# A change to a kernel

A Trainium2 kernel in Tile for eight cores. Each change is traced through the code before it is run; then its result is given, and at the end why.

## The inputs

From the reference program:

~~~python
D_MODEL = 1024
BATCH = 1
SEQ = 1024
DEPTH = 2
GRID_W = 64
EPS = 1e-6
ROPE_THETA = 10000.0
Q_BLOCK = 128
MLA_HEADS = 6
MLA_NOPE = 64
MLA_ROPE = 32
MLA_V = 64
MLA_QK = MLA_NOPE + MLA_ROPE
Q_LORA = 256
KV_LORA = 128
MLA_WIDTH = MLA_HEADS * MLA_V
NA_HEADS = 6
NA_DIM = 64
NA_WIDTH = NA_HEADS * NA_DIM
NA_KR_MAX = 8
NA_KC = 16
DIFF_HEADS = 4
DIFF_QK = 32
DIFF_V = 2 * DIFF_QK
DIFF_WIDTH = DIFF_HEADS * DIFF_V
MIX_WIDTH = MLA_WIDTH + NA_WIDTH + DIFF_WIDTH
IN_SIZES = (Q_LORA, KV_LORA, MLA_ROPE, 3 * NA_WIDTH, 3 * DIFF_WIDTH, MLA_WIDTH, NA_WIDTH, DIFF_WIDTH)
N_IN = sum(IN_SIZES)
IN_SPLITS = tuple(sum(IN_SIZES[:i + 1]) for i in range(len(IN_SIZES) - 1))
kernel_name = "hybrid_mla_natten_diff_encoder"
_drawn_inputs = setup_float32
def setup_float32(seed: int = 0) -> dict:
    key = jax.random.key(0)
    ks = jax.random.split(key, 24)
    f32 = jnp.float32
    L = DEPTH
    def nrm(k, shape, s):
        return jax.random.normal(k, shape, f32) * s
    def gain(k, shape):
        return 1.0 + 0.05 * jax.random.normal(k, shape, f32)
    return {
        "x": jax.random.normal(ks[0], (BATCH, SEQ, D_MODEL), f32),
        "c": jax.random.normal(ks[1], (BATCH, D_MODEL), f32),
        "ada_w": nrm(ks[2], (L, D_MODEL, 3 * D_MODEL), 0.5 * D_MODEL ** -0.5),
        "ada_b": nrm(ks[3], (L, 3 * D_MODEL), 0.02),
        "norm_g": gain(ks[4], (L, D_MODEL)),
        "w_in": nrm(ks[5], (L, D_MODEL, N_IN), D_MODEL ** -0.5),
        "q_lat_g": gain(ks[6], (L, Q_LORA)),
        "w_uq": nrm(ks[7], (L, Q_LORA, MLA_HEADS * MLA_QK), Q_LORA ** -0.5),
        "kv_lat_g": gain(ks[8], (L, KV_LORA)),
        "w_ukv": nrm(ks[9], (L, KV_LORA, MLA_HEADS * (MLA_NOPE + MLA_V)), KV_LORA ** -0.5),
        "mla_q_g": gain(ks[10], (L, MLA_QK)),
        "mla_k_g": gain(ks[11], (L, MLA_QK)),
        "na_q_g": gain(ks[12], (L, NA_DIM)),
        "na_k_g": gain(ks[13], (L, NA_DIM)),
        "na_rpb": nrm(ks[14], (L, NA_HEADS, 2 * NA_KR_MAX - 1, 2 * NA_KC - 1), 0.1),
        "diff_q_g": gain(ks[15], (L, DIFF_QK)),
        "diff_k_g": gain(ks[16], (L, DIFF_QK)),
        "lam_q1": nrm(ks[17], (L, DIFF_QK), 0.1),
        "lam_k1": nrm(ks[18], (L, DIFF_QK), 0.1),
        "lam_q2": nrm(ks[19], (L, DIFF_QK), 0.1),
        "lam_k2": nrm(ks[20], (L, DIFF_QK), 0.1),
        "subln_g": gain(ks[21], (L, DIFF_V)),
        "w_out": nrm(ks[22], (L, MIX_WIDTH, D_MODEL), MIX_WIDTH ** -0.5),
    }
def setup_float32(seed=0):
    import zlib
    import numpy as np
    out = dict(_drawn_inputs(seed))
    spreads = {}
    factors = {'ada_b': 4.734,
     'norm_g': 7.898,
     'q_lat_g': 8.0,
     'w_uq': 4.107,
     'kv_lat_g': 8.0,
     'mla_q_g': 8.0,
     'mla_k_g': 8.0,
     'na_q_g': 8.0,
     'na_k_g': 8.0,
     'na_rpb': 8.0,
     'diff_q_g': 8.0,
     'diff_k_g': 8.0,
     'lam_q1': 8.0,
     'lam_k1': 8.0,
     'lam_q2': 8.0,
     'lam_k2': 8.0,
     'subln_g': 8.0}
    for name, (base, spread) in spreads.items():
        noise = np.random.default_rng([zlib.crc32(name.encode()), seed]).standard_normal(out[name].shape)
        drawn = base * np.exp(spread * noise) if base else spread * noise
        out[name] = __import__('jax').numpy.asarray(drawn.astype(out[name].dtype))
    for name, factor in factors.items():
        out[name] = (out[name] * factor).astype(out[name].dtype)
    return out
def setup_inputs():
    return {k: jnp.asarray(v).astype(jnp.bfloat16) for k, v in setup_float32(0).items()}
~~~

## The kernel

This version passes the check below. Parts that the changes do not touch are left out, as marked.

~~~python
import math
import ml_dtypes
import numpy as np
import concourse.bass as bass
from concourse import mybir
from concourse.expressions import smax, smin
F32 = mybir.dt.float32
F16 = mybir.dt.float16
BF = mybir.dt.bfloat16
AF = mybir.ActivationFunctionType
ALU = mybir.AluOpType
AX = mybir.AxisListType
ET = mybir.EngineType
EPS = 1e-6
GROUP = [list(range(8))]
def input_shard_spec():
    a = ("core_a", "core_b", "hbm")
    return {"x": (None, a, None), "ada_w": (None, None, a), "ada_b": (None, a)}
def _mask_table():
    m = np.full((8, 128, 5, 128), -1e30, np.float32)
    p = np.arange(128)
    for c in range(8):
# ... lines 23 to 52 left out
def kernel(tc, ins, outs):
    nc = tc.nc
    out = outs[0]
    V, A, G, PE, SP = nc.vector, nc.scalar, nc.gpsimd, nc.tensor, nc.sync
# ... lines 57 to 65 left out
    rp_d = [nc.dram_tensor(f"rpad{l}", [94, 127], BF) for l in range(2)]
    scr_d = nc.dram_tensor("scratch", [4, 8], F16)
    gn_d = nc.dram_tensor("gath_na", [8, 128, 1158], F16)
# ... lines 69 to 74 left out
    with st:
        cp = st.enter_context(tc.tile_pool(name="const", bufs=1))
        wk = st.enter_context(tc.tile_pool(name="work", bufs=1))
        gp = st.enter_context(tc.tile_pool(name="gath", bufs=1))
        ps = st.enter_context(tc.psum_pool(name="ps", bufs=1))
        st.enter_context(tc.manual_schedule(engines={ET.SP, ET.PE}))
        def pS(shape=(128, 512), dt=F32, name="pS"):
            return ps.tile(list(shape), dt, name=name, tag="s", bufs=3)
        def pT(shape=(128, 512), dt=F32, name="pT"):
            return ps.tile(list(shape), dt, name=name, tag="t", bufs=3)
        def small(shape, dt=F32, name="sm"):
            return ps.tile(list(shape), dt, name=name, tag="sm", bufs=2)
        def tl(shape, dt=F32, name="t", tag=None, bufs=1):
            return wk.tile(list(shape), dt, name=name, tag=tag or name, bufs=bufs)
        def bc(ap, shape):
            return ap.broadcast_to(list(shape))
        mt = cp.tile([128, 8, 98], F16, name="mt")
        V.memset(mt[:], 0.0)
        mTn = [cp.tile([128, 128], F16, name=f"mTn{i}") for i in range(3)]
        for t in mTn:
            V.memset(t[:], 0.0)
        gd = gp.tile([128, 8, 1284], F16, name="gd")
        gm = gp.tile([128, 8, 1926], F16, name="gm")
        sd = gp.tile([128, 1284], F16, name="sd")
        sm_ = gp.tile([128, 1926], F16, name="sm_")
        sn = gp.tile([128, 1158], F16, name="sn")
# ... lines 101 to 105 left out
        for v_ in (sd_v, sm_v, sn_v):
            V.memset(v_[:, :, 64:65], 1.0)
        vrow = cp.tile([22, 128], BF, name="vrow")
        A.dma_start(vrow[0:8, :], ins["c"][0].rearrange("(k p) -> k p", p=128))
        identb = cp.tile([128, 128], BF, name="identb")
        SP.dma_start(identb[:], identb_d[:, :])
        A.dma_start(vrow[8:14, :], ins["ada_b"].rearrange("l (k p) -> (l k) p", p=128))
        x_tok = cp.tile([128, 1024], BF, name="x_tok")
        SP.dma_start(x_tok[:], ins["x"][0])
        A.dma_start(vrow[14:22, :], ins["norm_g"][0].rearrange("(k p) -> k p", p=128))
        def load_ada(l):
            t = tl([128, 8, 384], BF, name=f"ada{l}", tag="wD" if l == 0 else "wA")
            SP.dma_start(t[:], ins["ada_w"][l].rearrange("(k p) n -> p k n", p=128))
            return t
        ada = {0: load_ada(0)}
        sel = cp.tile([6, 384], F16, name="sel")
        SP.dma_start(sel[:], sel_d[:, :])
        ident16 = cp.tile([128, 128], F16, name="ident16")
        SP.dma_start(ident16[:], ident16_d[:, :])
        ident32 = cp.tile([128, 128], F32, name="ident32")
        SP.dma_start(ident32[:], ident_d[:, :])
        WG = {"A": (1824, 2336), "B": (0, 416), "C": (800, 1568), "D": (416, 800), "E": (1568, 1824), "F": (2336, 3360)}
        def load_w(l, g):
            a, b = WG[g]
            t = tl([128, 8, b - a], BF, name=f"w{g}{l}", tag=f"w{g}")
            src = ins["w_in"][l].rearrange("(k p) n -> p k n", p=128)[:, :, a:b]
            if b - a > 512:
                m = (b - a) // 2
                SP.dma_start(t[:, :, 0:m], src[:, :, 0:m])
                SP.dma_start(t[:, :, m:], src[:, :, m:])
            else:
                SP.dma_start(t[:], src)
            return t
        def load_wout(l):
            t = tl([128, 8, 1024], BF, name=f"wout{l}", tag="wF")
            src = ins["w_out"][l].rearrange("(k p) n -> p k n", p=128)
            SP.dma_start(t[:, 4:8], src[:, 4:8])
            SP.dma_start(t[:, 0:4], src[:, 0:4])
            return t
        def load_lat(l):
            ukv = tl([128, 768], BF, name=f"ukv{l}", tag="ukv")
            SP.dma_start(ukv[:], ins["w_ukv"][l])
            uq = tl([128, 2, 576], BF, name=f"uq{l}", tag="uq")
            SP.dma_start(uq[:], ins["w_uq"][l].rearrange("(k p) n -> p k n", p=128))
            return uq, ukv
# ... lines 151 to 153 left out
        rope = cp.tile([128, 64], F32, name="rope")
        G.dma_start(rope[:], rope_d[bass.ds(pid * 128, 128), :])
        for nm in ("diff_k_g", "mla_k_g", "diff_q_g", "mla_q_g", "na_k_g", "na_q_g"):
            n = ins[nm].shape[-1]
            G.dma_start(grow[0:1, :, go[nm]:go[nm] + n], ins[nm].rearrange("(a l) n -> a l n", a=1))
        W = {0: {}, 1: {}}
        ng = {}
        W[0]["A"] = load_w(0, "A")
        W[0]["E"] = load_w(0, "E")
        onesb = cp.tile([1, 128], BF, name="onesb")
        V.memset(onesb[:], 1.0)
        eps = cp.tile([128, 1], F32, name="eps")
        V.memset(eps[:], EPS)
        sixty = cp.tile([128, 1], F32, name="sixty")
# ... lines 168 to 170 left out
        vec = cp.tile([128, 22], F32, name="vec")
        V.tensor_copy(vec[:], pv_[:])
        sc = cp.tile([128, 8], F32, name="sc")
        sc2 = cp.tile([128, 8, 2], F16, name="sc2")
        A.activation(sc[:], vec[:, 0:8], AF.Exp, scale=-1.0)
        V.tensor_scalar(sc[:], sc[:], 1e30, 1.0, ALU.min, ALU.add)
        V.reciprocal(sc[:], sc[:])
        V.tensor_tensor(sc[:], sc[:], vec[:, 0:8], ALU.mult)
        V.tensor_copy(sc2[:, :, 0], sc[:])
        V.tensor_tensor(sc2[:, :, 1], sc[:], sc2[:, :, 0], ALU.subtract)
        modg = {}
        def mod_vec(l):
            pm = small([128, 3, 2], name="pmod")
            for q in range(3):
                for k in range(8):
                    PE.matmul(pm[:, q, :], ada[l][:, k, q * 128:(q + 1) * 128], sc2[:, k, :], start=(k == 0), stop=(k == 7))
            mc = tl([128, 3], name="mc")
            V.tensor_tensor(mc[:], pm[:, :, 0], vec[:, 8 + 3 * l:11 + 3 * l], ALU.add)
            V.tensor_tensor(mc[:], mc[:], pm[:, :, 1], ALU.add)
            m2 = tl([128, 3, 2], F16, name="m2")
            V.tensor_copy(m2[:, :, 0], mc[:])
            V.tensor_tensor(m2[:, :, 1], mc[:], m2[:, :, 0], ALU.subtract)
            pmt = small([6, 128], F16, name="pmodT")
            PE.transpose(pmt[:], m2[:].rearrange("p q t -> p (q t)"), ident16[:])
            modr = tl([6, 128], F16, name="modr")
            V.tensor_copy(modr[:], pmt[:])
            return modr
        def mod_send(l, modr):
            modg[l] = tl([6, 8, 128], F16, name=f"modg{l}", tag="modg")
            with tc.collective(replica_groups=GROUP, shared_outs=[modg[l][:]], sems=1) as c_:
                inc = c_.remote_dma_broadcast_einops(modg[l][:], modr[:], remote_sem=c_.sems[0], repeat="R p f -> S p R f")
                c_.wait_inc(c_.sems[0], inc, acquire=[modg[l][:]])
        def mod_bc(dst, l, which, half):
            for i in range(4):
                r_, q = divmod(8 * which + 4 * half + i, 3)
                PE.matmul(dst[:, i * 128:(i + 1) * 128], sel[:, q * 128:(q + 1) * 128], modg[l][:, r_, :], start=True, stop=True)
        def rstd(ss, name, bias=None):
            n = ss.shape[-1]
            r = tl([128, n], name=name, tag="rs", bufs=6)
            A.activation(r[:], ss, AF.Ln, bias=eps[:] if bias is None else bias)
            A.activation(r[:], r[:], AF.Exp, scale=-0.5)
            return r
        def w4(name):
            return tl([128, 1024], name=name, tag="w4", bufs=2)
        junk = tl([128, 1024], BF, name="junk", tag="hlT")
# ... lines 216 to 228 left out
        gb, RT, neglam = {}, {}, {}
        lam_init = [0.8 - 0.6 * math.exp(-0.3 * l) for l in range(2)]
        def gains(l):
            g_ = cp.tile([128, 576], BF, name=f"gb{l}")
            pg = small([128, 512], name="pg")
            PE.matmul(pg[:, 0:384], onesb[:], grow[0:1, l, 0:384], start=True, stop=True)
            (V.tensor_copy if l == 0 else A.copy)(g_[:, 0:384], pg[:, 0:384])
            gb[l] = g_
            RT[l] = {}
        def table(l, nm, eng):
            o = {"dk": 352, "dq": 320, "mk": 160, "mq": 64}[nm]
            g_ = gb[l]
            c_ = cp.tile([128, 64], F32, name=f"rt_{nm}{l}")
            eng.tensor_tensor(c_[:, 0:32], g_[:, o:o + 32], rope[:, 0:32], ALU.mult)
            eng.tensor_tensor(c_[:, 32:48], g_[:, o + 16:o + 32], rope[:, 32:48], ALU.mult)
            eng.tensor_tensor(c_[:, 48:64], g_[:, o:o + 16], rope[:, 48:64], ALU.mult)
            RT[l][nm] = c_
        def lam(l):
            g_ = gb[l]
            pg = small([128, 512], name="pg")
            PE.matmul(pg[:, 0:192], onesb[:], grow[0:1, l, 384:576], start=True, stop=True)
            sub = cp.tile([128, 64], F32, name=f"sub{l}")
            A.activation(sub[:], pg[:, 0:64], AF.Copy, scale=1.0 - lam_init[l])
            A.copy(g_[:, 448:576], pg[:, 64:192])
            gb[l, "sub"] = sub
            lv = cp.tile([128, 64], F32, name=f"lv{l}")
            ls = cp.tile([128, 2], F32, name=f"ls{l}")
            G.tensor_tensor(lv[:, 0:32], g_[:, 448:480], g_[:, 480:512], ALU.mult)
            G.tensor_tensor(lv[:, 32:64], g_[:, 512:544], g_[:, 544:576], ALU.mult)
            V.tensor_reduce(ls[:], lv[:].rearrange("p (a n) -> p a n", a=2), AX.X, ALU.add)
            A.activation(ls[:], ls[:], AF.Exp)
            nl = cp.tile([128, 1], F32, name=f"nl{l}")
            V.tensor_tensor(nl[:], ls[:, 1:2], ls[:, 0:1], ALU.subtract)
            V.tensor_scalar(nl[:], nl[:], -lam_init[l], None, ALU.add)
            neglam[l] = nl
        mod_send(0, mod_vec(0))
        SP.dma_start(scr_d[0:1, 0:1], modg[0][0:1, 0, 0:1])
        gains(0)
        table(0, "dk", V)
        table(0, "mk", G)
        table(0, "dq", G)
        table(0, "mq", G)
        rt_ = {}
        for l in range(2):
            rt_[l] = cp.tile([94, 31], BF, name=f"rpt{l}")
# ... lines 274 to 276 left out
        latg = cp.tile([128, 2, 384], BF, name="latg")
        def load_latg(l):
            SP.dma_start(latg[:, l, 256:384], ins["kv_lat_g"][l:l + 1, :].broadcast_to([128, 128]))
            SP.dma_start(latg[:, l, 0:256], ins["q_lat_g"][l:l + 1, :].broadcast_to([128, 256]))
# ... lines 281 to 283 left out
        mask = cp.tile([128, 640], BF, name="mask")
        G.dma_start(mask[:], mask_d[bass.ds(pid, 1), :, :].rearrange("a p n -> (a p) n"))
        for nm in ("subln_g", "lam_q1", "lam_k1", "lam_q2", "lam_k2"):
            n = ins[nm].shape[-1]
            G.dma_start(grow[0:1, :, go[nm]:go[nm] + n], ins[nm].rearrange("(a l) n -> a l n", a=1))
        flip = cp.tile([128, 128], BF, name="flip")
        SP.dma_start(flip[:], flip_d[:, :])
        seln = cp.tile([128, 256], F16, name="seln")
        SP.dma_start(seln[:], seln_d[:, 0:256])
        def bias_rows(l):
            rp_ = tl([94, 127], BF, name=f"rpp{l}")
            G.memset(rp_[:], 0.0)
            G.tensor_scalar(rp_[:, 48:79], rt_[l][:, ::-1], 8.0, 0.0, ALU.mult, ALU.add)
            SP.dma_start(rp_d[l][:, :], rp_[:])
        BT = {}
        def load_bt(l, ja, jb):
            if ja == 0:
                BT[l] = tl([128, 5, 6, 128], BF, name=f"bt{l}", tag="bt")
            bt = BT[l]
            for j in range(ja, jb):
                for kr in range(2):
                    for qr in range(2):
                        base = rp_d[l][bass.ds(dr0 + (2 * j + kr - qr), 1), :]
                        src = bass.AP(base.tensor, base.offset, [[1, 64], [15 * 127, 6], [1, 64]])
                        SP.dma_start(bt[kr * 64:(kr + 1) * 64, j, :, qr * 64:(qr + 1) * 64], src)
        def mask_bt(l):
            for j in range(5):
                G.tensor_tensor(BT[l][:, j, :, :], BT[l][:, j, :, :],
                                bc(mask[:, j * 128:(j + 1) * 128].unsqueeze(1), [128, 6, 128]), ALU.add)
        def hT_pair(l):
            hhT = tl([128, 1024], F16, name=f"hhT{l}", tag="hhT")
            hlT = tl([128, 1024], F16, name=f"hlT{l}", tag="hlT") if l == 0 else None
            return hhT, hlT
        for l in range(2):
            bias_rows(l)
        pmc = small([128, 24], name="pmc")
        for r_ in range(8):
            PE.matmul(pmc[:, 3 * r_:3 * r_ + 3], modg[0][:, r_, :], sel[:, ::128], start=True, stop=True)
# ... lines 322 to 336 left out
        def layer(l, hT):
# ... lines 338 to 340 left out
            g_ = gb[l]
            def proj(dst, wt, a, b, lo):
                lo = lo if two else 0
                for k in range(8):
                    PE.matmul(dst, hh[:, k * 128:(k + 1) * 128], wt[:, k, a:b], start=(k == 0), stop=(k == 7 and not lo))
                if lo:
                    for k in range(8):
                        PE.matmul(dst[:, 0:lo], hl[:, k * 128:(k + 1) * 128], wt[:, k, a:a + lo], start=False, stop=(k == 7))
            def sums(srcs, H, d, n, name):
                sq = tl([128, H, d], name="sq" + name, tag="sq")
                o = 0
                for s_ in srcs:
                    k = s_.shape[1]
                    A.activation(sq[:, o:o + k], s_, AF.Square, scale=n ** -0.5)
                    o += k
                ss = tl([128, H], name="ss" + name, tag="ss", bufs=4)
                V.tensor_reduce(ss[:], sq[:], AX.X, ALU.add)
                return ss
            def rope_raw(dst, src, tab, H, name, eng=V):
                u = tl([128, H, 32], name="ru" + name, tag="ru", bufs=2)
                v4 = src.rearrange("p h (a e) -> p h a e", a=2)
                eng.tensor_tensor(u[:].rearrange("p h (a e) -> p h a e", a=2), v4[:, :, ::-1, :],
                                bc(tab[:, 32:64].rearrange("p (a e) -> p a e", a=2).unsqueeze(1), [128, H, 2, 16]), ALU.mult)
                eng.tensor_tensor(dst, src, bc(tab[:, 0:32].unsqueeze(1), [128, H, 32]), ALU.mult)
                eng.tensor_tensor(dst, dst, u[:], ALU.add)
            def scaled(r, rs, H, d, hi, lo, eng):
                rb = bc(rs[:].unsqueeze(2), [128, H, d])
                if not two:
                    eng.tensor_tensor(hi, r, rb, ALU.mult)
                    return
                t = tl([128, H, d], name="tsc", tag="tsc", bufs=2)
                eng.tensor_tensor(t[:], r, rb, ALU.mult)
                A.copy(hi, t[:])
                eng.tensor_tensor(lo, t[:], hi, ALU.subtract)
            def transposes(dst, src_of, n, rows, eng):
                pt = small([128, 1024], F16, name="ptr")
                for i in range(n):
                    PE.transpose(pt[0:rows, i * 128:(i + 1) * 128], src_of(i), ident16[:])
                eng(dst, pt[0:rows, 0:n * 128])
# ... lines 380 to 398 left out
            def send_d():
                if two:
                    transposes(sd[0:96, 0:1024], lambda i: kst[:, i, :], 8, 96, V.tensor_copy)
                    cc.remote_dma_broadcast_einops(gd[:], sd[:], remote_sem=cc.sems[0], repeat="R p f -> S p R f")
                    return
                pt = small([128, 1024], F16, name="ptr")
                for b in range(3):
                    n = 96 if b < 2 else 64
                    PE.transpose(pt[0:n, b * 128:(b + 1) * 128], kst[:, 3 * b:3 * b + n // 32, :].rearrange("p u d -> p (u d)"), ident16[:])
                V.tensor_copy(sd[0:96, 640:896], pt[0:96, 0:256])
                V.tensor_copy(sd[0:64, 896:1024], pt[0:64, 256:384])
                cc.remote_dma_broadcast_einops(gd[:, :, 640:1284], sd[:, 640:1284], remote_sem=cc.sems[0], repeat="R p f -> S p R f")
# ... lines 411 to 430 left out
            def t_lat():
                if two:
                    transposes(lT[:], lambda i: lat2[:, i // 3, (i % 3) * 128:(i % 3 + 1) * 128], 6, 128, V.tensor_copy)
                else:
                    transposes(lT[:, 0:384], lambda i: lat[:, i * 128:(i + 1) * 128], 3, 128, V.tensor_copy)
            def na_head(p_, o, name, hi, lo, eng):
                src = p_[:, 0:384].rearrange("p (h e) -> p h e", e=64)
                ss = sums([src], 6, 64, 64, name)
                r = tl([128, 6, 64], name="r" + name, tag="r", bufs=2)
                V.tensor_tensor(r[:], src, bc(g_[:, o:o + 64].unsqueeze(1), [128, 6, 64]), ALU.mult)
                rs = rstd(ss[:], "rs" + name)
                scaled(r[:], rs, 6, 64, hi, lo, eng)
            mxs, out_d = {}, []
            def S(kind, u):
                if kind not in mxs:
                    mxs[kind] = tl([128, 8, 2], name="mx" + kind, tag="mx", bufs=3)
                mx = mxs[kind]
                def na(i, j0, j1):
                    n = (j1 - j0) * 128
                    s_ = pS(name="sn")
                    qq = q1T[:, u, :] if two else q1T[0:96, u, :]
                    kk = kna[:, j0:j1, u * 128:(u + 1) * 128] if two else kna[0:96, j0:j1, u * 128:(u + 1) * 128]
                    PE.matmul(s_[:, 0:n], qq, kk, start=True, stop=False)
                    for j in range(j0, j1):
                        PE.matmul(s_[:, (j - j0) * 128:(j - j0 + 1) * 128], BT[l][:, j, u, :], flip[:], start=False, stop=(j == j1 - 1))
                    V.tensor_reduce(mx[:, u, i:i + 1], s_[:, 0:n], AX.X, ALU.max)
# ... lines 457 to 471 left out
                return [lambda: full(0), lambda: full(1)]
            def mrows(kind, u0, n, slot):
                mx = mxs[kind]
                mm = tl([128, 4], name="mm", bufs=2)
# ... lines 476 to 483 left out
                def rows():
                    pt = pS([128, 512], F16, name="ptm")
                    if kind == "n" and two:
                        PE.transpose(pt[0:4, 0:128], mna[:].rearrange("p h t -> p (h t)"), ident16[:])
                        A.copy(mTn[u0 // 2][0:4, :], pt[0:4, 0:128])
                        return
                    for i in range(n):
                        PE.transpose(pt[0:98, i * 128:(i + 1) * 128], mt[:, slot + i, :], ident16[:])
                    dst = {"d": qdT, "n": q1T, "m": qlT if two else qhT}[kind]
                    A.copy(dst[96:98, u0:u0 + n, :], pt[96:98, 0:n * 128].rearrange("p (u t) -> p u t", t=128))
                return rows
            def P_of(pt_, n, scale):
                P = tl([128, 512], F16, name="P", tag="P", bufs=4)
                A.activation(P[:, 0:n], pt_[:, 0:n], AF.Exp, scale=scale)
                return P
            def ST(kind, u, pv):
                def na(j0, j1):
                    n = (j1 - j0) * 128
                    s_ = pT(name="stn")
                    PE.matmul(s_[:, 0:n], flip[:], BT[l][:, j0:j1, u, :], start=True, stop=False)
                    if two:
                        sl = seln[:, (u % 2) * 128:(u % 2 + 1) * 128]
                        PE.matmul(s_[:, 0:n], sl, bc(mTn[u // 2][:].unsqueeze(1), [128, j1 - j0, 128]), start=False, stop=False)
                    for j in range(j0, j1):
                        d = s_[:, (j - j0) * 128:(j - j0 + 1) * 128]
                        if two:
                            PE.matmul(d, kna[:, j, u * 128:(u + 1) * 128], q1T[:, u, :], start=False, stop=False)
                            PE.matmul(d, kna[:, j, u * 128:(u + 1) * 128], q2T[:, u, :], start=False, stop=(j == j1 - 1))
                        else:
                            PE.matmul(d, kna[0:98, j, u * 128:(u + 1) * 128], q1T[0:98, u, :], start=False, stop=(j == j1 - 1))
                    P = P_of(s_, n, 0.125)
                    def values():
                        for j in range(j0, j1):
                            PE.matmul(pv, P[:, (j - j0) * 128:(j - j0 + 1) * 128], kna[:, j, 768 + u * 65:833 + u * 65], start=(j == 0), stop=(j == 4))
                    return values
                def full(a):
                    s_ = pT(name="st" + kind)
                    for i in range(4):
                        j = a * 4 + i
                        d = s_[:, i * 128:(i + 1) * 128]
                        if kind == "d":
                            c0 = u * 128 if two else 640 + (u // 3) * 128
                            PE.matmul(d, gd[0:98, j, c0:c0 + 128], qdT[0:98, u, :], start=True, stop=True)
                        elif two:
                            c0 = u * 128
                            PE.matmul(d, gm[0:96, j, c0:c0 + 128], qhT[0:96, u, :], start=True, stop=False)
                            PE.matmul(d, gm[0:96, j, 768 + c0:896 + c0], qhT[0:96, u, :], start=False, stop=False)
                            PE.matmul(d, gm[0:98, j, c0:c0 + 128], qlT[0:98, u, :], start=False, stop=True)
                        else:
                            c0 = 768 + u * 128
                            PE.matmul(d, gm[0:98, j, c0:c0 + 128], qhT[0:98, u, :], start=True, stop=True)
                    P = P_of(s_, 512, (32 if kind == "d" else 96) ** -0.5)
                    def values():
                        for i in range(4):
                            j = a * 4 + i
                            v_ = gd[:, j, 1024 + (u // 2) * 65:1089 + (u // 2) * 65] if kind == "d" else gm[:, j, 1536 + u * 65:1601 + u * 65]
                            PE.matmul(pv, P[:, i * 128:(i + 1) * 128], v_, start=(j == 0), stop=(j == 7))
                    return values
                if kind == "n":
                    return [lambda: na(0, 3), lambda: na(3, 5)]
                return [lambda: full(0), lambda: full(1)]
            def out_T(k0, n, eng):
                pt = pS([128, 512], F16, name="pto")
                for i in range(n):
                    PE.transpose(pt[:, i * 128:(i + 1) * 128], ocat[:, (k0 + i) * 128:(k0 + i + 1) * 128], ident16[:])
                eng(oT[:, k0 * 128:(k0 + n) * 128], pt[:, 0:n * 128])
            def evac(pv, n, name):
                o = tl([128, n, 65], name="ev" + name, tag="ev", bufs=2)
                A.copy(o[:], pv[:])
                rl = tl([128, 4], name="rl", bufs=2)
                V.reciprocal(rl[:, 0:n], o[:, :, 64])
                return o, rl
            def fin_d(pv, hp):
                o, rl = evac(pv, 4, "d")
                rn = tl([128, 2], name="rn", bufs=2)
                V.tensor_scalar(rn[:], rl[:, 1::2], neglam[l][:], None, ALU.mult)
                G.tensor_tensor(o[:, 0::2, 0:64], o[:, 0::2, 0:64], bc(rl[:, 0::2].unsqueeze(2), [128, 2, 64]), ALU.mult)
                G.tensor_tensor(o[:, 1::2, 0:64], o[:, 1::2, 0:64], bc(rn[:].unsqueeze(2), [128, 2, 64]), ALU.mult)
                G.tensor_tensor(o[:, 0::2, 0:64], o[:, 0::2, 0:64], o[:, 1::2, 0:64], ALU.add)
                G.tensor_tensor(o[:, 1::2, 0:64], o[:, 0::2, 0:64], o[:, 0::2, 0:64], ALU.mult)
                sso = tl([128, 2], name="sso", bufs=2)
                V.tensor_reduce(sso[:], o[:, 1::2, 0:64], AX.X, ALU.add)
                rs = tl([128, 2], name="rsod", tag="rs", bufs=6)
                A.activation(rs[:], sso[:], AF.Ln, bias=eps[:], scale=1.0 / 64)
                A.activation(rs[:], rs[:], AF.Exp, scale=-0.5)
                G.tensor_tensor(o[:, 0::2, 0:64], o[:, 0::2, 0:64], bc(rs[:].unsqueeze(2), [128, 2, 64]), ALU.mult)
                c_ = slice(768 + 2 * hp * 64, 896 + 2 * hp * 64)
                G.tensor_tensor(ocat[:, c_].rearrange("p (h e) -> p h e", e=64), o[:, 0::2, 0:64],
                                sg[:, c_].rearrange("p (h e) -> p h e", e=64), ALU.mult)
                out_d.append(lambda: out_T(6 + hp, 1, A.copy))
            def fin_h(pv, u0, n, o, tail):
                c_ = slice(o + u0 * 64, o + (u0 + n) * 64)
                dst, gate = (t[:, c_].rearrange("p (h e) -> p h e", e=64) for t in (ocat, sg))
                if tail:
                    rl = tl([128, 4], name="rl", bufs=2)
                    V.reciprocal(rl[:, 0:n], pv[:, :, 64])
                    for i in range(n):
                        V.scalar_tensor_tensor(dst[:, i], pv[:, i, 0:64], rl[:, i:i + 1], gate[:, i], ALU.mult, ALU.mult)
                    return
                e, rl = evac(pv, n, "h")
                G.tensor_tensor(e[:, :, 0:64], e[:, :, 0:64], bc(rl[:, 0:n].unsqueeze(2), [128, n, 64]), ALU.mult)
                G.tensor_tensor(dst, e[:, :, 0:64], gate, ALU.mult)
            groups = [("d", 0, 4), ("d", 4, 4), ("m", 0, 3), ("m", 3, 3), ("n", 0, 3), ("n", 3, 3)]
            py = []
            def py_part(a, ks, first=False, last=False):
                if first:
                    py.append(pS(name=f"py{a}"))
                for k in ks:
                    PE.matmul(py[a][:], oT[:, k * 128:(k + 1) * 128], wo[:, k, a * 512:(a + 1) * 512],
                              start=(first and k == ks[0]), stop=(last and k == ks[-1]))
            s_seq = []
            slot = 0
            for kind, n in (("d", 8), ("m", 6), ("n", 6)):
                for u in range(n):
                    c_ = S(kind, u)
                    s_seq += [(c_[0], None), (c_[1], (kind, u - 1, 2, slot) if u % 2 else None)]
                    slot = (slot + u % 2 * 2) % 8
            late = []
            def s_step():
                for e in late:
                    e[0] -= 1
                while late and late[0][0] <= 0:
                    late.pop(0)[1]()
                if s_seq:
                    f, g = s_seq.pop(0)
                    f()
                    if g:
                        late.append([4, mrows(*g)])
            def steps(n):
                for _ in range(n):
                    s_step()
# ... lines 615 to 628 left out
            def send_n():
                if two:
                    transposes(sn[:, 0:768], lambda i: nk[:, i, :], 6, 128, A.copy)
                else:
                    G.tensor_scalar(sn[64:128, 0:768], w["ukv"][64:128, :], 0.0, 64.0, ALU.mult, ALU.add)
                    transposes(sn[0:64, 0:768], lambda i: nk[:, i, 0:64], 6, 64, A.copy)
                cc.remote_dma_broadcast_einops(gn_d[:, :, :], sn[:], remote_sem=cc.sems[2], repeat="R p f -> S R p f")
# ... lines 636 to 654 left out
            def send_m():
                if two:
                    transposes(sm_[0:96, 0:768], lambda i: kh[:, i, :], 6, 96, A.copy)
                    transposes(sm_[0:96, 768:1536], lambda i: kl[:, i, :], 6, 96, V.tensor_copy)
                    cc.remote_dma_broadcast_einops(gm[:], sm_[:], remote_sem=cc.sems[1], repeat="R p f -> S p R f")
                else:
                    transposes(sm_[0:96, 768:1536], lambda i: kh[:, i, :], 6, 96, V.tensor_copy)
                    cc.remote_dma_broadcast_einops(gm[:, :, 768:1926], sm_[:, 768:1926], remote_sem=cc.sems[1], repeat="R p f -> S p R f")
# ... lines 663 to 684 left out
            def t_dq():
                transposes(qdT[0:96].rearrange("p u t -> p (u t)"), lambda i: qst[:, i, :], 8, 96, A.copy)
# ... lines 687 to 725 left out
            def t_mq():
                transposes(qhT[0:96].rearrange("p u t -> p (u t)"), lambda i: qh[:, i, :], 6, 96, A.copy)
                if two:
                    transposes(qlT[0:96].rearrange("p u t -> p (u t)"), lambda i: ql[:, i, :], 6, 96, A.copy)
# ... lines 730 to 742 left out
            def t_nq():
                if two:
                    transposes(q1T[:].rearrange("p u t -> p (u t)"), lambda i: q1[:, i, :], 6, 128, A.copy)
                    transposes(q2T[:].rearrange("p u t -> p (u t)"), lambda i: q2[:, i, :], 6, 128, V.tensor_copy)
                else:
                    transposes(q1T[0:96].rearrange("p u t -> p (u t)"), lambda i: q1[:, i, 0:96], 6, 96, A.copy)
            if two:
                lam(0)
            gs, gt = w4("gs"), w4("gt")
            sg = tl([128, 1024], F16, name="sg")
            def gate_half(a):
                s_ = slice(a * 512, (a + 1) * 512)
                pg = (pS, pT)[a](name="pgate")
                proj(pg[:], w["F"], a * 512, (a + 1) * 512, 0)
                A.activation(gs[:, s_], pg[:], AF.Relu, bias=sixty[:])
                A.activation(gt[:, s_], gs[:, s_], AF.Exp, scale=-1.0, bias=sixty[:])
                A.activation(gt[:, s_], gt[:, s_], AF.Ln, bias=1.0)
                A.activation(gt[:, s_], gt[:, s_], AF.Exp, scale=-1.0)
            def gate_fin():
                V.scalar_tensor_tensor(sg[:, 0:768], gs[:, 0:768], -60.0, gt[:, 0:768], ALU.add, ALU.mult)
                d_ = slice(768, 1024)
                V.scalar_tensor_tensor(gt[:, d_], gs[:, d_], -60.0, gt[:, d_], ALU.add, ALU.mult)
                G.tensor_tensor(sg[:, d_].rearrange("p (h e) -> p h e", e=64), gt[:, d_].rearrange("p (h e) -> p h e", e=64),
                                bc(gb[l, "sub"][:].unsqueeze(1), [128, 4, 64]), ALU.mult)
# ... lines 767 to 778 left out
            gate_fin()
            t_nq()
            wo = load_wout(l)
            def next_mod():
                mod_send(1, mod_vec(1))
                SP.dma_start(scr_d[2:3, 0:1], modg[1][0:1, 7, 0:1])
                load_latg(1)
                ng[1] = tl([128, 1024], BF, name="ng1", tag="ng")
                SP.dma_start(ng[1][:], ins["norm_g"][1:2, :].broadcast_to([128, 1024]))
                for g in "AB":
                    W[1][g] = load_w(1, g)
                W[1]["uq"], W[1]["ukv"] = load_lat(1)
                W[1]["E"] = load_w(1, "E")
                W[1]["D"] = load_w(1, "D")
                gains(1)
                for nm in ("dk", "dq", "mk", "mq"):
                    table(1, nm, G)
                lam(1)
                return
            def mod_rows():
                AB = w4("A2"), w4("B2")
                for a in range(2):
                    s_ = slice(a * 512, (a + 1) * 512)
                    psc, psh = pS(name="psc"), pS(name="psh")
                    mod_bc(psc, 1, 1, a)
                    mod_bc(psh, 1, 0, a)
                    V.scalar_tensor_tensor(AB[0][:, s_], psc[:], 1.0, ng[1][:, s_], ALU.add, ALU.mult)
                    A.copy(AB[1][:, s_], psh[:])
                return AB
            mask_bt(l)
            ocat = tl([128, 1024], F16, name="ocat", tag="hk")
            oT = tl([128, 1024], F16, name="oT", tag="hlT")
            pend = []
            def flush(keep=0):
                while len(pend) > keep:
                    pend.pop(0)()
            def values_then(v_, kind, u, u0, n, pv):
                def g():
                    v_()
                    if u < u0 + n - 1:
                        return
                    if kind == "d":
                        fin_d(pv, u0 // 4)
                    else:
                        fin_h(pv, u0, n, 384 if kind == "n" else 0, kind == "n" and u0 == 3)
                return g
            fill = []
            while len(s_seq) > 31:
                s_step()
            for gi, (kind, u0, n) in enumerate(groups):
                if gi == 2 and two:
                    next_mod()
                if gi == 3:
                    fill.append(out_d[0])
                if gi == 4:
                    fill.append(out_d[1])
                if gi == 5:
                    while s_seq or late:
                        s_step()
                    AB = mod_rows() if two else None
                    fill += [lambda: out_T(0, 3, A.copy), lambda: py_part(0, (6, 7, 0), first=True), lambda: py_part(0, (1, 2)),
                             lambda: py_part(1, (6, 7, 0), first=True), lambda: py_part(1, (1, 2))]
                pv = small([128, n, 65], name="pv" + kind)
                for u in range(u0, u0 + n):
                    c_ = ST(kind, u, pv[:, u - u0, :])
                    pend.append(c_[0]())
                    flush(2)
                    s_step()
                    if fill:
                        fill.pop(0)()
                    pend.append(values_then(c_[1](), kind, u, u0, n, pv))
                    flush(2)
                    s_step()
            flush()
            while fill:
                fill.pop(0)()
            out_T(3, 3, V.tensor_copy)
            if two:
                W[1]["C"] = load_w(1, "C")
            for a in range(2):
                py_part(a, (3, 4, 5), last=True)
            if two:
                W[1]["F"] = load_w(1, "F")
                load_bt(1, 0, 5)
            return py, gbc, AB
        py, gbc, (A2, B2) = layer(0, hT0)
# ... lines 865 to 887 left out
        py, gbc, _ = layer(1, hT1)
# ... lines 889 to 895 left out
        with tc.collective(replica_groups=GROUP, shared_outs=[gm[:]], sems=1) as c_:
            inc = c_.remote_dma_broadcast_einops(fin, xo[:], remote_sem=c_.sems[0], repeat="R p f -> S p R f")
            c_.wait_inc(c_.sems[0], inc, acquire=[gm[:]])
        SP.dma_start(out[0].rearrange("(r p) f -> p r f", r=8), fin)
~~~

## The check

Each version is built for the chip and then run in the instruction-level simulator with its race detector on. The run must end, and the outputs must be finite and agree with the reference within bounds. A version can fail by a data race, a semaphore race, a deadlock, NaN or inf, wrong values, a read of memory that it has not written, or a refusal by the build. The simulator fills memory that was never written with NaN and refuses most reads of bytes that still belong to an earlier tile. Tile gives a tile its slot at its first write; tiles of one tag take their slots in the order in which the code first writes them, while other ready work may be reordered; a deadlock over slots is found when the kernel is built.

## Change 1, to the kernel above

~~~diff
--- before.py
+++ after.py
@@ -179,21 +179,25 @@
         V.tensor_copy(sc2[:, :, 0], sc[:])
         V.tensor_tensor(sc2[:, :, 1], sc[:], sc2[:, :, 0], ALU.subtract)
         modg = {}
-        def mod_vec(l):
-            pm = small([128, 3, 2], name="pmod")
+        def mod_vec(l, run):
+            pm = small([128, 3, 2], name="pmod") if l == 0 else pS([128, 3, 2], name="pmod")
             for q in range(3):
                 for k in range(8):
                     PE.matmul(pm[:, q, :], ada[l][:, k, q * 128:(q + 1) * 128], sc2[:, k, :], start=(k == 0), stop=(k == 7))
             mc = tl([128, 3], name="mc")
-            V.tensor_tensor(mc[:], pm[:, :, 0], vec[:, 8 + 3 * l:11 + 3 * l], ALU.add)
-            V.tensor_tensor(mc[:], mc[:], pm[:, :, 1], ALU.add)
             m2 = tl([128, 3, 2], F16, name="m2")
-            V.tensor_copy(m2[:, :, 0], mc[:])
-            V.tensor_tensor(m2[:, :, 1], mc[:], m2[:, :, 0], ALU.subtract)
-            pmt = small([6, 128], F16, name="pmodT")
-            PE.transpose(pmt[:], m2[:].rearrange("p q t -> p (q t)"), ident16[:])
             modr = tl([6, 128], F16, name="modr")
-            V.tensor_copy(modr[:], pmt[:])
+            def f1():
+                V.tensor_tensor(mc[:], pm[:, :, 0], vec[:, 8 + 3 * l:11 + 3 * l], ALU.add)
+                V.tensor_tensor(mc[:], mc[:], pm[:, :, 1], ALU.add)
+                V.tensor_copy(m2[:, :, 0], mc[:])
+                V.tensor_tensor(m2[:, :, 1], mc[:], m2[:, :, 0], ALU.subtract)
+            def f2():
+                pmt = small([6, 128], F16, name="pmodT") if l == 0 else pS([6, 128], F16, name="pmodT")
+                PE.transpose(pmt[:], m2[:].rearrange("p q t -> p (q t)"), ident16[:])
+                V.tensor_copy(modr[:], pmt[:])
+            run(2, f1)
+            run(4, f2)
             return modr
         def mod_send(l, modr):
             modg[l] = tl([6, 8, 128], F16, name=f"modg{l}", tag="modg")
@@ -261,7 +265,7 @@
             V.tensor_tensor(nl[:], ls[:, 1:2], ls[:, 0:1], ALU.subtract)
             V.tensor_scalar(nl[:], nl[:], -lam_init[l], None, ALU.add)
             neglam[l] = nl
-        mod_send(0, mod_vec(0))
+        mod_send(0, mod_vec(0, lambda n, f: f()))
         SP.dma_start(scr_d[0:1, 0:1], modg[0][0:1, 0, 0:1])
         gains(0)
         table(0, "dk", V)
@@ -306,10 +310,9 @@
                         base = rp_d[l][bass.ds(dr0 + (2 * j + kr - qr), 1), :]
                         src = bass.AP(base.tensor, base.offset, [[1, 64], [15 * 127, 6], [1, 64]])
                         SP.dma_start(bt[kr * 64:(kr + 1) * 64, j, :, qr * 64:(qr + 1) * 64], src)
-        def mask_bt(l):
-            for j in range(5):
-                G.tensor_tensor(BT[l][:, j, :, :], BT[l][:, j, :, :],
-                                bc(mask[:, j * 128:(j + 1) * 128].unsqueeze(1), [128, 6, 128]), ALU.add)
+        def mask_bt(l, j):
+            G.tensor_tensor(BT[l][:, j, :, :], BT[l][:, j, :, :],
+                            bc(mask[:, j * 128:(j + 1) * 128].unsqueeze(1), [128, 6, 128]), ALU.add)
         def hT_pair(l):
             hhT = tl([128, 1024], F16, name=f"hhT{l}", tag="hhT")
             hlT = tl([128, 1024], F16, name=f"hlT{l}", tag="hlT") if l == 0 else None
@@ -547,33 +550,42 @@
                 for i in range(n):
                     PE.transpose(pt[:, i * 128:(i + 1) * 128], ocat[:, (k0 + i) * 128:(k0 + i + 1) * 128], ident16[:])
                 eng(oT[:, k0 * 128:(k0 + n) * 128], pt[:, 0:n * 128])
+            def after(n, f):
+                late.append([n, f])
             def evac(pv, n, name):
                 o = tl([128, n, 65], name="ev" + name, tag="ev", bufs=2)
                 A.copy(o[:], pv[:])
-                rl = tl([128, 4], name="rl", bufs=2)
-                V.reciprocal(rl[:, 0:n], o[:, :, 64])
-                return o, rl
+                return o, tl([128, 4], name="rl", bufs=2)
+            def heads(t, c_):
+                return t[:, c_].rearrange("p (h e) -> p h e", e=64)
             def fin_d(pv, hp):
                 o, rl = evac(pv, 4, "d")
                 rn = tl([128, 2], name="rn", bufs=2)
-                V.tensor_scalar(rn[:], rl[:, 1::2], neglam[l][:], None, ALU.mult)
-                G.tensor_tensor(o[:, 0::2, 0:64], o[:, 0::2, 0:64], bc(rl[:, 0::2].unsqueeze(2), [128, 2, 64]), ALU.mult)
-                G.tensor_tensor(o[:, 1::2, 0:64], o[:, 1::2, 0:64], bc(rn[:].unsqueeze(2), [128, 2, 64]), ALU.mult)
-                G.tensor_tensor(o[:, 0::2, 0:64], o[:, 0::2, 0:64], o[:, 1::2, 0:64], ALU.add)
-                G.tensor_tensor(o[:, 1::2, 0:64], o[:, 0::2, 0:64], o[:, 0::2, 0:64], ALU.mult)
                 sso = tl([128, 2], name="sso", bufs=2)
-                V.tensor_reduce(sso[:], o[:, 1::2, 0:64], AX.X, ALU.add)
-                rs = tl([128, 2], name="rsod", tag="rs", bufs=6)
-                A.activation(rs[:], sso[:], AF.Ln, bias=eps[:], scale=1.0 / 64)
-                A.activation(rs[:], rs[:], AF.Exp, scale=-0.5)
-                G.tensor_tensor(o[:, 0::2, 0:64], o[:, 0::2, 0:64], bc(rs[:].unsqueeze(2), [128, 2, 64]), ALU.mult)
+                rs = tl([128, 2], name="rsod", bufs=2)
+                oa, ob = o[:, 0::2, 0:64], o[:, 1::2, 0:64]
                 c_ = slice(768 + 2 * hp * 64, 896 + 2 * hp * 64)
-                G.tensor_tensor(ocat[:, c_].rearrange("p (h e) -> p h e", e=64), o[:, 0::2, 0:64],
-                                sg[:, c_].rearrange("p (h e) -> p h e", e=64), ALU.mult)
-                out_d.append(lambda: out_T(6 + hp, 1, A.copy))
+                def f1():
+                    V.reciprocal(rl[:], o[:, :, 64])
+                    V.tensor_scalar(rn[:], rl[:, 1::2], neglam[l][:], None, ALU.mult)
+                    G.tensor_tensor(oa, oa, bc(rl[:, 0::2].unsqueeze(2), [128, 2, 64]), ALU.mult)
+                    G.tensor_tensor(ob, ob, bc(rn[:].unsqueeze(2), [128, 2, 64]), ALU.mult)
+                    G.tensor_tensor(oa, oa, ob, ALU.add)
+                    G.tensor_tensor(ob, oa, oa, ALU.mult)
+                def f2():
+                    V.tensor_reduce(sso[:], ob, AX.X, ALU.add)
+                def f3():
+                    A.activation(rs[:], sso[:], AF.Ln, bias=eps[:], scale=1.0 / 64)
+                    A.activation(rs[:], rs[:], AF.Exp, scale=-0.5)
+                    G.tensor_tensor(oa, oa, bc(rs[:].unsqueeze(2), [128, 2, 64]), ALU.mult)
+                    G.tensor_tensor(heads(ocat, c_), oa, heads(sg, c_), ALU.mult)
+                after(1, f1)
+                after(5, f2)
+                after(6, f3)
+                after(9, lambda: out_T(6 + hp, 1, A.copy))
             def fin_h(pv, u0, n, o, tail):
                 c_ = slice(o + u0 * 64, o + (u0 + n) * 64)
-                dst, gate = (t[:, c_].rearrange("p (h e) -> p h e", e=64) for t in (ocat, sg))
+                dst, gate = heads(ocat, c_), heads(sg, c_)
                 if tail:
                     rl = tl([128, 4], name="rl", bufs=2)
                     V.reciprocal(rl[:, 0:n], pv[:, :, 64])
@@ -581,8 +593,11 @@
                         V.scalar_tensor_tensor(dst[:, i], pv[:, i, 0:64], rl[:, i:i + 1], gate[:, i], ALU.mult, ALU.mult)
                     return
                 e, rl = evac(pv, n, "h")
-                G.tensor_tensor(e[:, :, 0:64], e[:, :, 0:64], bc(rl[:, 0:n].unsqueeze(2), [128, n, 64]), ALU.mult)
-                G.tensor_tensor(dst, e[:, :, 0:64], gate, ALU.mult)
+                def f1():
+                    V.reciprocal(rl[:, 0:n], e[:, :, 64])
+                    G.tensor_tensor(e[:, :, 0:64], e[:, :, 0:64], bc(rl[:, 0:n].unsqueeze(2), [128, n, 64]), ALU.mult)
+                    G.tensor_tensor(dst, e[:, :, 0:64], gate, ALU.mult)
+                after(1, f1)
             groups = [("d", 0, 4), ("d", 4, 4), ("m", 0, 3), ("m", 3, 3), ("n", 0, 3), ("n", 3, 3)]
             py = []
             def py_part(a, ks, first=False, last=False):
@@ -602,8 +617,10 @@
             def s_step():
                 for e in late:
                     e[0] -= 1
-                while late and late[0][0] <= 0:
-                    late.pop(0)[1]()
+                now = [e for e in late if e[0] <= 0]
+                late[:] = [e for e in late if e[0] > 0]
+                for e in now:
+                    e[1]()
                 if s_seq:
                     f, g = s_seq.pop(0)
                     f()
@@ -748,6 +765,10 @@
                     transposes(q1T[0:96].rearrange("p u t -> p (u t)"), lambda i: q1[:, i, 0:96], 6, 96, A.copy)
             if two:
                 lam(0)
+                gains(1)
+                for nm in ("dk", "dq", "mk", "mq"):
+                    table(1, nm, G)
+                lam(1)
             gs, gt = w4("gs"), w4("gt")
             sg = tl([128, 1024], F16, name="sg")
             def gate_half(a):
@@ -779,33 +800,31 @@
             gate_fin()
             t_nq()
             wo = load_wout(l)
+            AB = []
             def next_mod():
-                mod_send(1, mod_vec(1))
-                SP.dma_start(scr_d[2:3, 0:1], modg[1][0:1, 7, 0:1])
-                load_latg(1)
-                ng[1] = tl([128, 1024], BF, name="ng1", tag="ng")
-                SP.dma_start(ng[1][:], ins["norm_g"][1:2, :].broadcast_to([128, 1024]))
-                for g in "AB":
-                    W[1][g] = load_w(1, g)
-                W[1]["uq"], W[1]["ukv"] = load_lat(1)
-                W[1]["E"] = load_w(1, "E")
-                W[1]["D"] = load_w(1, "D")
-                gains(1)
-                for nm in ("dk", "dq", "mk", "mq"):
-                    table(1, nm, G)
-                lam(1)
-                return
-            def mod_rows():
-                AB = w4("A2"), w4("B2")
-                for a in range(2):
-                    s_ = slice(a * 512, (a + 1) * 512)
-                    psc, psh = pS(name="psc"), pS(name="psh")
-                    mod_bc(psc, 1, 1, a)
-                    mod_bc(psh, 1, 0, a)
-                    V.scalar_tensor_tensor(AB[0][:, s_], psc[:], 1.0, ng[1][:, s_], ALU.add, ALU.mult)
-                    A.copy(AB[1][:, s_], psh[:])
-                return AB
-            mask_bt(l)
+                modr = mod_vec(1, after)
+                def f():
+                    mod_send(1, modr)
+                    SP.dma_start(scr_d[2:3, 0:1], modg[1][0:1, 7, 0:1])
+                    load_latg(1)
+                    ng[1] = tl([128, 1024], BF, name="ng1", tag="ng")
+                    SP.dma_start(ng[1][:], ins["norm_g"][1:2, :].broadcast_to([128, 1024]))
+                    for g in "AB":
+                        W[1][g] = load_w(1, g)
+                    W[1]["uq"], W[1]["ukv"] = load_lat(1)
+                    W[1]["E"] = load_w(1, "E")
+                    W[1]["D"] = load_w(1, "D")
+                after(5, f)
+            def mod_row(which, a):
+                if not AB:
+                    AB.extend((w4("A2"), w4("B2")))
+                s_ = slice(a * 512, (a + 1) * 512)
+                p_ = pS(name="pmr")
+                mod_bc(p_, 1, which, a)
+                if which:
+                    V.scalar_tensor_tensor(AB[0][:, s_], p_[:], 1.0, ng[1][:, s_], ALU.add, ALU.mult)
+                else:
+                    A.copy(AB[1][:, s_], p_[:])
             ocat = tl([128, 1024], F16, name="ocat", tag="hk")
             oT = tl([128, 1024], F16, name="oT", tag="hlT")
             pend = []
@@ -823,35 +842,34 @@
                         fin_h(pv, u0, n, 384 if kind == "n" else 0, kind == "n" and u0 == 3)
                 return g
             fill = []
-            while len(s_seq) > 31:
-                s_step()
-            for gi, (kind, u0, n) in enumerate(groups):
-                if gi == 2 and two:
-                    next_mod()
-                if gi == 3:
-                    fill.append(out_d[0])
-                if gi == 4:
-                    fill.append(out_d[1])
-                if gi == 5:
-                    while s_seq or late:
-                        s_step()
-                    AB = mod_rows() if two else None
-                    fill += [lambda: out_T(0, 3, A.copy), lambda: py_part(0, (6, 7, 0), first=True), lambda: py_part(0, (1, 2)),
-                             lambda: py_part(1, (6, 7, 0), first=True), lambda: py_part(1, (1, 2))]
-                pv = small([128, n, 65], name="pv" + kind)
-                for u in range(u0, u0 + n):
-                    c_ = ST(kind, u, pv[:, u - u0, :])
-                    pend.append(c_[0]())
-                    flush(2)
+            with tc.manual_schedule(engines={ET.DVE, ET.Pool, ET.Activation}):
+                while len(s_seq) > 31:
                     s_step()
-                    if fill:
-                        fill.pop(0)()
-                    pend.append(values_then(c_[1](), kind, u, u0, n, pv))
-                    flush(2)
-                    s_step()
-            flush()
-            while fill:
-                fill.pop(0)()
+                for gi, (kind, u0, n) in enumerate(groups):
+                    if gi == 1:
+                        for j in range(5):
+                            after(1 + 2 * j, lambda j=j: mask_bt(l, j))
+                    if gi == 3 and two:
+                        next_mod()
+                    if gi == 5:
+                        if two:
+                            fill += [lambda w_=w_, a=a: mod_row(w_, a) for a in range(2) for w_ in (1, 0)]
+                        fill += [lambda: out_T(0, 3, A.copy), lambda: py_part(0, (6, 7, 0), first=True), lambda: py_part(0, (1, 2)),
+                                 lambda: py_part(1, (6, 7, 0), first=True), lambda: py_part(1, (1, 2))]
+                    pv = small([128, n, 65], name="pv" + kind)
+                    for u in range(u0, u0 + n):
+                        c_ = ST(kind, u, pv[:, u - u0, :])
+                        for x in range(2):
+                            v_ = c_[x]()
+                            pend.append(values_then(v_, kind, u, u0, n, pv) if x else v_)
+                            flush(2)
+                            s_step()
+                            if fill:
+                                fill.pop(0)()
+                flush()
+                while fill:
+                    fill.pop(0)()
+                assert not late and not s_seq
             out_T(3, 3, V.tensor_copy)
             if two:
                 W[1]["C"] = load_w(1, "C")
~~~

### Trace

1. Hunks in order.
   - `mod_vec(l, run)`: layer 1 takes `pm` and `pmt` from tag "s" (3 banks) instead of "sm"; its vector work becomes f1 and f2.
   - The first call passes an immediate `run`.
   - `mask_bt(l, j)`: one j per call.
   - `fin_d`, `fin_h`, `evac`: work is cut into delayed closures; `rsod` gets its own tag with 2 buffers.
   - `s_step`: fires every due entry, not only the head of the list.
   - `gains(1)`, the tables and `lam(1)` move ahead of the gates.
   - `next_mod` moves to gi 3, with the send delayed by 5. `mod_row` runs as four fills.
   - The group loop goes under `manual_schedule` for DVE, Pool and Activation; the mask is delayed into group 1; the drain at gi 5 is removed; an assert is added.

2. Timeline. `s_seq` has 16 + 12 + 12 = 40 entries. Some leading `steps` calls are left out, but `while len(s_seq) > 31` brings the pops to at least 9. Taking 9, the loop's chunk k (1 to 40) is followed by s_step 9 + k. Groups cover k = 1-8, 9-16, 17-22, 23-28, 29-34 and 35-40. Values of chunk k run at chunk k + 2, by `flush(2)`.

3. Is the BT mask applied before the first "n" score? It is registered before k = 9, so j = 0 fires at step 18 and j = 4 at step 26. The first "n" score is index 28, popped at step 29. `ST` for "n" starts at k = 29. More than 12 early pops would be needed to reverse this; the printed threshold of 31 points to 9. `j=j` binds each index. All five Pool writes precede the reads in code order, and Tile tracks them. Holds.

4. Without the drain at gi 5, are the max rows for u = 4, 5 written in time? Odd u registers `mrows` with 4. For "n", the second chunks of u = 1, 3, 5 are at steps 32, 36 and 40, so rows fire at 36, 40 and 44. `ST` u = 0 starts before step 38, u = 2 before 42, u = 4 before 46. Every row write precedes its `mTn` or `q1T` reader. Changing head-only firing to all-due firing leaves these rows on the same count. Part of `mrows` is left out, but it is not altered.

5. d finish. Group 0 ends at k = 8, so its values and `evac` run at k = 10, before step 19. f1 fires at 19, f2 at 23, f3 at 24, `out_T(6)` at 27. Group 1: registered before 27; 27, 31, 32, 35. f1 writes `rl` and `rn` before Pool reads them; f2 reads `ob` after its square; f3 reads `sso` after f2; `out_T` reads `ocat` after f3. `hp` is a parameter, so each lambda keeps its own. Operands are SBUF for Pool; no PSUM reaches it.

6. Can the "ev" tag (2 slots) lock? Third `evac`, group 2, comes at k = 24, before step 33; slot one was last read at step 24. Fourth at k = 30, before 39; its slot was last read at 32. Fifth at k = 36; group 2's f1 ran at 33. `rl`, `rn`, `sso`, `rsod` follow the same spacing. The tail `rl` comes after group 4's f1 at 45 and reuses group 3's slot, last read at 39. No reader of a reused slot lies behind the new writer.

7. Can `pm` in tag "s" starve PE? It is written before k = 23; `after(2)` makes f1 fire at step 33. Between them, step 32 takes a "ptm" tile for m rows (registered at 28) and one score tile: three tiles in all. The next score tile comes in step 33 after the late entries, f1 among them, so `pm` has its readers issued first. If the rows entry shifted to step 33 ahead of f1, the count is still `pm` plus two. f2 at 35 allocates `pmt`, transposes and copies at once; F16 output matches F16 input. `pm`'s three groups share a bank but run one after another, which the Trainium skill's PSUM page allows: a start clears only bits of finished groups.

8. "sm" inside the loop now holds only `pv`. Group g + 1's first value matmul follows group g's last, and each `evac` is issued before a third `pv` write. "t" tiles are consumed at once; a "P" tile is read two chunks later with 4 buffers.

9. `py` tiles. In layer 0, fills at k = 35 to 40 are four `mod_row`, `out_T(0,3)`, then py0's first part; the rest follow the flush. Each `mod_row` tile is read in its own call. py0 and py1 then pin two "s" slots, and `out_T(3, 3)` takes the third. In layer 1, `out_T(0,3)` is popped after step 44, which was the last "ptm" tile; py0 and py1 come later. Columns 0:384 of `ocat` are finished at steps 33 and 39; oT 6 and 7 at 27 and 35.

10. Send for layer 1. f fires at step 36, after f2 wrote `modr` at 35. `modg[1]` replaces `modg[0]` in a one-slot tag, now later than before. `mod_row` reads `modg[1]` and `ng[1]` from k = 35, step 44, after f. W[1]["A"] reuses "wA", the tag of `ada[1]`, only after `pm`'s matmuls in code order. Could a collective wait stall an in-order engine for ever? Every core issues its send before its wait at the same point, and the send needs f2's work, which lies earlier. No cycle is visible; how the collective places its own instructions is not printed.

11. `gains(1)`, tables and `lam(1)` early. They need `grow`, filled for both layers, `rope` and `onesb`, all written earlier; results are "const" tiles with names per layer, so layer 0's `gb[0]`, `sub0` and `nl0` stay. Their "sm" tiles are evacuated in the same calls. Both `gains` and `lam` write `gb[1]` before any table or layer 1 read.

12. `AB`: A2 and B2 take the two "w4" slots after `gate_fin`'s last read of `gs` and `gt`. Four fills cover (1,0), (0,0), (1,1), (0,1), so both halves of both tensors are written. The returned two-item list unpacks into `(A2, B2)`; layer 1 ignores its empty list.

13. Assert. The last late entries fire at 44 (rows) and 45 (group 4's f1); group 5 uses the tail branch and adds none. The loop ends at step 49 with `s_seq` empty since 40. More early pops would only bring this forward. The assert holds.

14. Nested `manual_schedule`: inside, five engines follow code order if the sets add up. With every wait and slot release pointing backwards in code order (steps 6 to 10), in-order queues have no cycle. Whether nesting adds or replaces is not printed; either way dependencies remain tracked by Tile.

15. Weighing. No fault was found. Riskiest is `pm` in the three-slot tag "s", closed by `run(2, f1)` firing ahead of the fourth tile; next is the delayed mask, closed by step 26 against 29. The residual doubt is the collective inside the nested manual scope. A pass is expected.

Verdict before the run: it passes the check (chance of passing: 80 in 100).

### Result

The version passed the check.

## Why change 1 passed

A near version produced NaN or inf:

~~~text
concourse.bass_interp.WorkerFailure: Worker process crashed during simulation: 1 (exit code 1), 2 (exit code 1), 3 (exit code 1), 4 (exit code 1), 5 (exit code 1), 6 (exit code 1), 7 (exit code 1), 8 (exit code 1)
Worker 1 raised bass_rust.NonfiniteError: rl_1677 has 2816 nonfinite elements, 11.458333333333332%
(The other workers' errors are in this exception's `raised`, and on stderr.)
~~~

From that version to this one:

~~~diff
--- before.py
+++ after.py
@@ -849,5 +849,5 @@
                     if gi == 1:
                         for j in range(5):
-                            after(2 + 3 * j, lambda j=j: mask_bt(l, j))
+                            after(1 + 2 * j, lambda j=j: mask_bt(l, j))
                     if gi == 3 and two:
                         next_mod()
~~~

The easiest place to break is the moment at which the mask enters `BT`. `mask_bt(l, j)` is now a delayed call, registered at `gi == 1`. With nine early pops, 17 steps have run by then, so `after(1 + 2 * j, ...)` fires j = 0 to 4 at steps 18, 20, 22, 24 and 26. The first "n" scores, `na(0, 3)` and `na(3, 5)` for u = 0, are popped at steps 29 and 30. All five masks precede them.

The near version's `after(2 + 3 * j, ...)` gives 19, 22, 25, 28 and 31; j = 4 is at p + 22 for p early pops, and the `while` makes p at least 9. Mask j = 4 misses step 30, so for u = 0 the keys of j = 4 enter the maximum unmasked; with nine early pops, u = 1 already reads masked ones. `ST` later reads the fully masked tile. With too large a maximum, likely every weight of some rows underflows to zero, and `V.reciprocal` gives inf.

The count fits: 11.4583% means 24576 elements, the broadcast `[128, 3, 64]` of `rl` in `fin_h`; 2816 / 64 is 44 rows, within one head's 128. The message names `rl_1677`, not the mask.

Tile keeps conflicting accesses in the order in which the code writes them, so a mask written after its reader is a legal order with wrong data. The kernel before the change called `mask_bt(l)` ahead of the loop.

On a chip. No chip run of this version is shown, and a pass in the simulator leaves that open.

The trace in hindsight. Step 3 decided it: it compared the mask's firing steps with the "n" scores, the very order that the near version breaks.

Its "More than 12 early pops would be needed to reverse this" is right against the first "n" score at step 29. Wrong data would need more than 13, because `BT` j = 4 is first read by `na(3, 5)` at step 30, and the mask fires at step p + 17 for p early pops.

One sentence of step 11 is false. "Both `gains` and `lam` write `gb[1]` before any table or layer 1 read" does not hold for `lam(1)`, which is called after the tables. It does no harm: the tables read only columns between 64 and 384, and `lam` writes columns 448 to 575.

Step 2 assumed nine early pops since the `steps` calls are left out; step 4 rested on the partly unseen `mrows`, and steps 10 and 14 on unprinted collective and nesting behaviour. The pass settles these doubts for the build and the simulator: no deadlock, and masks in time. It does not fix the pop count exactly.

To carry over. When an in-place update becomes a delayed call, compute the step at which its last piece fires and compare it with the first step that reads that piece, counting every reader, here the maximum pass as well as the later weights.
